# A change to a kernel

A Trainium2 kernel in raw Bass. Each change is traced through the code before it is run; then its result is given, and at the end why.

## The inputs

From the reference program:

~~~python
D_MODEL = 1024
BATCH = 1
SEQ = 256
DEPTH = 2
CHUNK = 64
Q_BLOCK = 128
P_DIM = 256
MLA_HEADS = 8
MLA_NOPE = 64
MLA_ROPE = 32
MLA_V = 64
Q_LORA = 256
KV_LORA = 256
ROPE_BASE = 10000.0
SB_HEADS = 8
SB_DIM = 64
FOX_HEADS = 16
FOX_DIM = 64
D_FF = ((-(-8 * D_MODEL // 3)) + 255) // 256 * 256
DEEPNORM_ALPHA = (2.0 * DEPTH) ** 0.25
DEEPNORM_BETA = (8.0 * DEPTH) ** -0.25
N_EVEN = (DEPTH + 1) // 2
N_ODD = DEPTH // 2
IN_A = Q_LORA + KV_LORA + MLA_ROPE
IN_B = 3 * SB_HEADS * SB_DIM
IN_C = 3 * FOX_HEADS * FOX_DIM + FOX_HEADS
MIX_A = MLA_HEADS * MLA_V + SB_HEADS * SB_DIM
MIX_C = FOX_HEADS * FOX_DIM
DEPTH_2 = 1
D_MIX = D_MODEL
RET_HEADS = 4
RET_DK = 128
RET_DV = 128
RET_CHUNK = 128
NSA_HEADS = 8
NSA_KV_GROUPS = 2
NSA_HPG = NSA_HEADS // NSA_KV_GROUPS
NSA_DH = 64
CMP_LEN = 32
CMP_STRIDE = 16
CMP_HID = 256
SEL_BLOCK = 64
SEL_TOPN = 16
WINDOW = 512
FORCED_SCORE = 1e9
ROPE_THETA = 10000.0
PEER_HEADS = 8
PEER_NKEYS = 128
PEER_TOPK = 16
PEER_DQ = 256
def setup_inputs(seed=0):
    out = dict(first_inputs(seed))
    for name, value in second_inputs(seed + 1).items():
        if name != "x":
            out[name + "_2"] = value
    return out
def setup_inputs(seed=0):
    import zlib
    import numpy as np
    out = dict(_drawn_inputs(seed))
    spreads = {}
    factors = {'a_q_norm': 8.0,
     'a_kv_norm': 8.0,
     'ple_b_gate': 8.0,
     'b_ada_2': 3.448,
     'g_norm_mix_2': 8.0,
     'pe_cmp_k_2': 8.0,
     'pe_cmp_v_2': 8.0,
     'w_cmp_k1_2': 3.569,
     'b_cmp_k1_2': 8.0,
     'w_cmp_k2_2': 3.546,
     'b_cmp_v1_2': 40.966,
     'g_norm_ffn_2': 7.647,
     'g_norm_final_2': 7.789}
    for name, (base, spread) in spreads.items():
        noise = np.random.default_rng([zlib.crc32(name.encode()), seed]).standard_normal(out[name].shape)
        drawn = base * np.exp(spread * noise) if base else spread * noise
        out[name] = __import__('jax').numpy.asarray(drawn.astype(out[name].dtype))
    for name, factor in factors.items():
        out[name] = (out[name] * factor).astype(out[name].dtype)
    return out
~~~

## The kernel

This version passes the check below. Parts that the changes do not touch are left out, as marked.

~~~python
from contextlib import ExitStack
import numpy as np
import concourse.bass as bass
from concourse import mybir
F32 = mybir.dt.float32
F32R = mybir.dt.float32r
U32 = mybir.dt.uint32
ALU = mybir.AluOpType
ACT = mybir.ActivationFunctionType
AX = mybir.AxisListType
ENG = mybir.EngineType
P = 128
# ... lines 13 to 30 left out
PH = 8
TOPK = 16
# ... lines 33 to 76 left out
def build(nc, a, out):
# ... lines 78 to 80 left out
    T, C, V, G = pe.e, act.e, dve.e, pool.e
# ... lines 82 to 116 left out
    s_low = nc.alloc_semaphore("piece_low")
# ... lines 118 to 131 left out
    def split_low(q, i=None, low=V):
        s = 0 if i is None else i * BODY
        slot = q % RING
        low.wait_ge(s_high, s + (q + 1))
        low.tensor_tensor(wl[q % AHEAD][:, :], ring[slot][:, :], wh[q % AHEAD][:, :],
                          ALU.subtract).then_inc(s_low, 1)
    def split(q, i=None, low=V):
        split_high(q, i)
        split_low(q, i, low)
    s_half = nc.alloc_semaphore("first_half_high")
    s_half_low = nc.alloc_semaphore("first_half_low")
    def first_split(q):
# ... lines 144 to 149 left out
        V.tensor_tensor(wl[q][:, HALF:PIECE], ring[q][:, HALF:PIECE], wh[q][:, HALF:PIECE], ALU.subtract).then_inc(s_low, 1)
    def piece_ops(q, s, products):
        if q >= AHEAD or s:
            T.wait_ge(s_low, s + (q + 1))
# ... lines 154 to 156 left out
    held = {"from": None, "late": None}
    def step(products, low=V, hold=False, meantime=None, late=False):
# ... lines 159 to 161 left out
        if hold and held["from"] is None:
            held["from"] = q
        if held["from"] is None:
# ... lines 165 to 167 left out
        if held["from"] is None:
            if late:
                held["late"] = q + AHEAD
            else:
                split_low(q + AHEAD, low=low)
                ada_step()
        return (s_used, q + 1)
    def held_pieces():
        return range(held["from"], pos["q"])
    def issued():
        return [(o.sem, o.n) for o in lanes if o.n] + [used_to_now()]
    def held_over(late=0):
        n = len(held_pieces()) + late
        held["from"] = None
        for _ in range(n):
            ada_step()
    def mm3(o, left, right, start, stop, low=None):
        T.matmul(o, left[0], right[0], start=start, stop=False, skip_group_check=True)
        T.matmul(o, left[0], right[1], start=False, stop=False, skip_group_check=True)
        if low:
            pe.wait(low)
# ... lines 189 to 196 left out
    def two_k(dst, j, nk, left, need, hold=False, by_token=False, meantime=None, late=False):
        def products(h, l):
            ks = (2 * j, 2 * j + 1)
            for a_, b_ in ((0, 0), (0, 1), (1, 0), (1, 1)):
                t, kk = (a_, b_) if by_token else (b_, a_)
                low = None
                if left[0] is xh and ks[kk] == 0 and operand["first"]:
                    pe.wait(operand["first_high"])
                    low = operand["first"]
                else:
                    need(ks[kk])
                if pos["q"] < AHEAD and (t, kk) == (0, 1):
                    T.wait_ge(s_low, pos["q"] + 1)
                k, ts, cs = ks[kk], slice(t * P, (t + 1) * P), slice(kk * HALF, (kk + 1) * HALF)
                last = mm3(dst[t], (left[0][:, k, ts], left[1][:, k, ts]), (h[:, cs], l[:, cs]), k == 0, k == nk - 1, low)
# ... lines 212 to 214 left out
        return step(products, hold=hold, meantime=meantime, late=late)
    def no_need(k):
        pass
    def project(left, nk, dst, width=HALF, need=no_need, hold=False, by_token=False, behind={}, hold_from=None, late=False):
        if width == HALF:
            for j in range(nk // 2):
                done = two_k(dst, j, nk, left, need_x if left[0] is xh else need,
                             hold and 2 * j + 2 == nk or hold_from is not None and j >= hold_from, by_token and 2 * j + 2 == nk, late=late and 2 * j + 4 == nk)
# ... lines 223 to 233 left out
    def feature_piece(dst, low=V):
# ... lines 235 to 240 left out
        return step(products, low)
# ... lines 242 to 256 left out
            dve.wait((ada["sem"][m % 2], 16 * (m // 2 + 1)), ada["cond"])
            ada["done"].append(dve.did(V.tensor_tensor_reduce(
                out=t[:, :], in0=t[:, :], in1=ada["silu_c"][:, :], scale=1.0, scalar=0.0,
                op0=ALU.mult, op1=ALU.add, accum_out=mod[:, m:m + 1])))
        ada["next"] = n + 1
    def keep_running(b, n):
        for _ in range(n):
            T.matmul(b[:, 0:P], ident, iota, start=True, stop=True, skip_group_check=True)
    def turn_halves(src, dst_banks, first, second):
        out = []
        for t, normed in ((0, first), (1, second)):
            for k in range(KD):
                pe.wait(normed[k // 4])
                last = T.transpose(dst_banks[k // 2][:, (k % 2) * S + t * P:(k % 2) * S + (t + 1) * P],
                                   src[:, t, k * P:(k + 1) * P], ident)
                if t == 1 and k % 2:
                    out.append(pe.did(last))
        return out
    def split_banks(banks, turned, gain, bias, tmp, lows):
        operand["ready"] = []
        highs = []
        late = 0 if held["late"] is None else 1
        for j in range(len(banks) + 1):
            if j == 0:
                dve.wait(turned[0])
                g = dve.did(V.tensor_scalar(tmp[:, 0, :], banks[0][:, 0:S], gain(0), bias(0), ALU.mult, ALU.add))
                C.wait_ge(*g)
                g1 = act.did(C.activation(tmp[:, 1, :], banks[0][:, S:2 * S], ACT.Identity, bias=bias(1), scale=gain(1)))
                V.wait_ge(*g)
                h = operand["first_high"] = dve.did(V.tensor_copy(xh[:, 0, :], tmp[:, 0, :]))
                V.wait_ge(*h)
                operand["first"] = dve.did(V.tensor_tensor(xl[:, 0, :], tmp[:, 0, :], xh[:, 0, :], ALU.subtract))
                C.wait_ge(*g1)
                highs.append((act.did(C.activation(xh[:, 1, :], tmp[:, 1, :], ACT.Copy)), None))
            elif j < len(banks):
                k = 2 * j
                dve.wait(turned[j])
                g = dve.did(V.tensor_scalar(tmp[:, k, :], banks[j][:, 0:S], gain(k), bias(k), ALU.mult, ALU.add))
                act.wait(g)
                g = act.did(C.activation(tmp[:, k + 1, :], banks[j][:, S:2 * S], ACT.Identity, bias=bias(k + 1),
                                         scale=gain(k + 1)))
                act.wait(g)
                src = tmp[:, k:k + 2, :]
                highs.append((act.did(C.activation(xh[:, 2 * j:2 * j + 2, :], src, ACT.Copy)), src))
            if j > 0:
                i = j - 1
                hi, src = highs[i]
                V.wait_ge(*hi)
                if i == 0:
                    lo = dve.did(V.tensor_tensor(xl[:, 1, :], tmp[:, 1, :], xh[:, 1, :], ALU.subtract))
                else:
                    lo = dve.did(V.tensor_tensor(xl[:, 2 * i:2 * i + 2, :], src, xh[:, 2 * i:2 * i + 2, :], ALU.subtract))
                operand["ready"].append(lo)
                if i in lows:
                    q = held["from"] + lows.index(i)
                    if held["late"] is not None:
                        V.wait_ge(s_low, held["late"] + 1)
                        held["late"] = None
                    split_low(q + AHEAD)
                    if q + 1 < pos["q"]:
                        split_high(q + 1 + AHEAD)
        held_over(late)
    def rsqrt(dst, src, eps_added):
        pool.wait(eps_added)
        return pool.did(G.tensor_tensor(dst, src, nhalf[:, 0:src.shape[1]], ALU.pow))
    uid = [0]
    def name(s):
        uid[0] += 1
        return f"{s}_{uid[0]}"
    def residual_half(z, st, g, t, y, src):
        V.wait_ge(*y)
        gs = slice(g * HALF, (g + 1) * HALF)
        m = dve.did(V.scalar_tensor_tensor(z[:, t, gs], x[:, t, gs], ALPHA, src[:, :], ALU.mult, ALU.add))
        V.wait_ge(*m)
        return dve.did(V.bn_stats(st[:, t, g, :], z[:, t, gs]))
    def token_scale(st, t, stats_done):
        V.wait_ge(*stats_done)
        m = dve.did(V.bn_aggr(ln_mv[:, t, :], st[:, t, :, :].rearrange("p c s -> p (c s)")))
        V.wait_ge(*m)
        e = dve.did(V.tensor_scalar(ln_var[:, t:t + 1], ln_mv[:, t, 1:2], 1e-5, None, ALU.add))
# ... lines 337 to 347 stand in the diff
        n0 = []
# ... lines 349 to 357 stand in the diff
            n1.append(dve.did(V.tensor_scalar(z[:, 1, gs], z[:, 1, gs], ln_mv[:, 1, 0:1], ln_rstd[:, 1:2],
                                              ALU.subtract, ALU.mult)))
        if -1 in lows:
            split_low(held["from"] + AHEAD)
            split_high(held["from"] + 1 + AHEAD)
        turned = turn_halves(z, turn_banks, n0, n1)
        split_banks(turn_banks, turned, lambda k: vcol(g, k), lambda k: vcol(b, k), xt_f, lows)
    rms = {"sv0": sb(base, "rms_sv0", [P, NT]), "sv": sb(base, "rms_sv", [P, NT]), "rr": sb(base, "rms_rr", [P, NT])}
    def rms_begin(ss, n, squared):
        sv0, src = rms["sv0"], ss[:, :, 0]
        V.wait_ge(*squared)
        if n > 1:
            m = dve.did(V.tensor_reduce(sv0[:, :], ss[:, :, 0:n], AX.X, ALU.add))
            V.wait_ge(*m)
            src = sv0[:, :]
        rms["first"] = dve.did(V.tensor_scalar(sv0[:, :], src, 1.0 / D, 1e-6, ALU.mult, ALU.add))
        rms["powers"] = {}
    def rms_token(ss, n, t, squared):
        V.wait_ge(*rms["first"])
        V.wait_ge(*squared)
        e = dve.did(V.scalar_tensor_tensor(rms["sv"][:, t:t + 1], ss[:, t, n:n + 1], 1.0 / D, rms["sv0"][:, t:t + 1],
                                           ALU.mult, ALU.add))
        G.wait_ge(*e)
        rms["powers"][t] = pool.did(G.tensor_tensor(rms["rr"][:, t:t + 1], rms["sv"][:, t:t + 1], nhalf[:, 0:1], ALU.pow))
    def x_block(t, g, r):
        gs = slice(g * HALF, (g + 1) * HALF)
        m = dve.did(V.tensor_tensor(x[:, t, gs], z[:, t, gs], rows[:, r, gs], ALU.mult))
        V.wait_ge(*m)
        return dve.did(V.tensor_tensor(x[:, t, gs], x[:, t, gs], rows[:, r + 1, gs], ALU.add))
    def rope(dst, src, cos, sin, h, d, scope_tiles, ready, free=None):
        ta, tb = scope_tiles
        hd = d // 2
        cb = cos.unsqueeze(1).broadcast_to([P, h, d])
        s1 = sin[:, 0:hd].unsqueeze(1).broadcast_to([P, h, hd])
        s2 = sin[:, hd:d].unsqueeze(1).broadcast_to([P, h, hd])
        tav = ta[:, 0:h * d].rearrange("p (h d) -> p h d", h=h)
        tbv = tb[:, 0:h * d].rearrange("p (h d) -> p h d", h=h)
        dve.wait(*ready, free)
        V.tensor_tensor(tav, src, cb, ALU.mult)
        V.tensor_tensor(tbv[:, :, 0:hd], src[:, :, hd:d], s1, ALU.mult)
        m = dve.did(V.tensor_tensor(tbv[:, :, hd:d], src[:, :, 0:hd], s2, ALU.mult))
        pool.wait(m)
        return pool.did(G.tensor_tensor(dst, tav, tbv, ALU.add)), m
    def values(o_banks, col, dv, w, v):
        T.matmul(o_banks[0][:, col:col + dv], w[:, 0:P], v[0], start=True, stop=True, skip_group_check=True)
        T.matmul(o_banks[1][:, col:col + dv], w[:, P:2 * P], v[0], start=True, stop=False, skip_group_check=True)
        return T.matmul(o_banks[1][:, col:col + dv], w[:, 2 * P:3 * P], v[1], start=False, stop=True,
                        skip_group_check=True)
    def head_region(b, h):
        return b[:, (h // 2 % 2) * S:(h // 2 % 2 + 1) * S]
    def apart(v, ts, lo=0, n=None):
        return v[:, ts, lo * P:(v.shape[2] if n is None else (lo + n) * P)].rearrange("p t (h d) -> p t h d", d=P)[:, :, :, 0:DH]
    def zero_between(v):
        return pool.did(G.memset(v[:, :, :].rearrange("p t (h d) -> p (t h) d", d=P)[:, :, DH:P], 0.0))
    def value_pair(v, s, h):
        c0 = h * P - (h % 2) * DH
        return v[:, s, c0:c0 + P]
    def values_T(o, w, v, first=True, last=True):
        T.matmul(o, v[0], w[:, 0:S], start=first, stop=False, skip_group_check=True)
        return T.matmul(o[:, P:S], v[1], w[:, S:384], start=False, stop=last, skip_group_check=True)
    def new_operand():
        operand["ready"] = [None] * (KD // 2)
        operand["first"] = None
    def deliver(j, b, done):
        src = b[:, :].rearrange("p (a t) -> p a t", a=2)
        act.wait(done)
        hi = act.did(C.activation(xh[:, 2 * j:2 * j + 2, :], src, ACT.Copy))
        dve.wait(hi)
        operand["ready"][j] = dve.did(V.tensor_tensor(xl[:, 2 * j:2 * j + 2, :], src, xh[:, 2 * j:2 * j + 2, :],
                                                      ALU.subtract))
    def softmax_stream(units, mask, scale, scores, turns, outs, taken, give, masked, fill, opened=None, closing=None,
                       same_step=False, between=None):
        n = name("ss")
        scope = ExitStack()
        sc = [sb(scope, f"{n}_s{i}", [P, 384]) for i in range(2)]
        pr = [sb(scope, f"{n}_p{i}", [P, 384]) for i in range(3)]
        pt = [sb(scope, f"{n}_t{i}", [P, 384]) for i in range(2)]
        nm = sb(scope, f"{n}_m", [P, len(units), NT])
        sums = sb(scope, f"{n}_sum", [P, len(units), NT])
        rec = sb(scope, f"{n}_rec", [P, len(units), NT])
# ... lines 438 to 453 left out
        for st in range(len(units) + 3):
# ... lines 455 to 552 left out
    with sp.Fori(1, pieces // RING) as i:
        for u in range(RING):
            sp.wait_ge(s_low, RING * i + (u - RING + 1))
            load_piece(u, RING * i + u)
    for q in range(pieces - pieces % RING, pieces):
        sp.wait_ge(s_low, q - RING + 1)
# ... lines 559 to 583 left out
    def mixer_a():
# ... lines 585 to 738 left out
        out_first = held["from"]
        held["from"] = None
# ... lines 741 to 754 left out
        def sb_softplus(h):
            V.wait_ge(*scored[h])
            dve.wait(ln)
            s1 = dve.did(V.scalar_tensor_tensor(lz[:, h, :], zb[h % 2][:, 0:384], 0.0, lz[:, h, :], ALU.max, ALU.add))
            V.wait_ge(*s1)
# ... lines 760 to 781 left out
        def fill(st):
# ... lines 783 to 787 left out
            if 3 <= st < 6:
                split(out_first + st - 3 + AHEAD, low=G)
# ... lines 790 to 804 left out
        V.wait_ge(s_low, out_first + 3 + AHEAD)
# ... lines 806 to 943 left out
    def ffn(st, scope, layer):
# ... lines 945 to 963 left out
        def products_side_by_side():
            T.wait_ge(s_low, q0 + 2)
# ... lines 966 to 1067 left out
        y = project((hh, hl), KF, sums[2:4], need=gated_in, hold=True, by_token=True, behind=behind, late=True)
# ... lines 1069 to 1075 left out
    def ple(scope, layer, p_in, product0, ss):
# ... lines 1077 to 1145 left out
        if layer == 0:
            split_high(held["from"] + AHEAD)
            gated(1, 0, first_token["done"])
            gated(1, 1, y1)
            split_high(held["from"] + 1 + AHEAD)
# ... lines 1151 to 1153 left out
            for q in held_pieces():
                split_low(q + AHEAD)
# ... lines 1156 to 1176 left out
        st = sb(scope, f"stats_mix{layer}", [P, NT, 2, 6])
# ... lines 1178 to 1201 left out
        st = sb(scope, f"stats{layer}", [P, NT, 2, 6])
# ... lines 1203 to 1217 left out
    def rms_operand(which, src, banks, dst, tmp):
# ... lines 1219 to 1223 left out
        split_high(held["from"] + AHEAD)
# ... lines 1225 to 1859 left out
    def lead_tile(u, i):
        n = 0 if i is None else i * BODY
        down(q0 + u, n, u, n, first=i is None and u < 3)
        split(q0 + u + AHEAD, i, low=G)
# ... lines 1864 to 1869 left out
    def feature_pair(dst):
        q = pos["q"]
        T.wait_ge(s_low, q + 2)
# ... lines 1873 to 1891 left out
    for st in range(2 * PH + 3):
# ... lines 1893 to 1895 left out
        elif 2 <= ph < 2 * PH:
            pe.wait(moved.get(ph - 3))
            if ph == 2:
                G.wait_ge(s_low, pos["q"] + AHEAD)
            y = feature_piece(QB[ph % 3][:, 0:S], low=G)
# ... lines 1901 to 1940 left out
    TV = carve(NT * PH, TOPK)
# ... lines 1942 to 1965 left out
    also = bank[0][:, 0:S]
# ... lines 1967 to 2003 left out
    s1 = dve.did(V.tensor_tensor(W3, TV, TV[:, :, 0:1].broadcast_to([P, NT * PH, TOPK]), ALU.subtract))
    act.wait(s1)
# ... lines 2006 to 2103 left out
    V.wait_ge(s_low, q1 + AHEAD)
# ... lines 2105 to 2153 left out
    def parts(u, n, used, s, last=False):
        if used is not None:
            V.wait_ge(s_used, s + used)
        high, low = two_parts(u, last)
        V.tensor_copy(high, tile_row(u, n)).then_inc(s_parts, 1)
        V.wait_ge(s_parts, n * 2 + (2 * u + 1))
        V.tensor_tensor(low, tile_row(u, n), high, ALU.subtract).then_inc(s_parts, 1)
    summed_up = {}
    def up(q, s, u, n, last=False):
        T.wait_ge(s_parts, n * 2 + (2 * u + 2))
        plain = isinstance(n, int)
        high, low = two_parts(u, last)
        def products(h, l):
            for t in range(NT):
                ts = slice(t * P, (t + 1) * P)
                for g in range(2):
                    gs = slice(g * HALF, (g + 1) * HALF)
                    last = mm3(bank[2 * g + t][:, :], (high[:, ts], low[:, ts]), (h[:, gs], l[:, gs]),
# ... lines 2172 to 2205 left out
    def last_up(q, u, t, g, first, last):
        if first:
            T.wait_ge(s_parts, 2 * u + 2)
            T.wait_ge(s_low, q + 1)
        high, low = two_parts(u, True)
        h, l = wh[q % AHEAD], wl[q % AHEAD]
        ts, gs = slice(t * P, (t + 1) * P), slice(g * HALF, (g + 1) * HALF)
        done = mm3(bank[2 * g + t][:, :], (high[:, ts], low[:, ts]), (h[:, gs], l[:, gs]), False, u == NE - 1)
# ... lines 2214 to 2244 left out
    G.wait_ge(s_low, pieces - RING + 1)
# ... lines 2246 to 2434 left out
~~~

## The check

Each version is built for the chip and then run in the instruction-level simulator with its race detector on. The run must end, and the outputs must be finite and agree with the reference within bounds. A version can fail by a data race, a semaphore race, a deadlock, NaN or inf, wrong values, a read of memory that it has not written, or a refusal by the build. The simulator fills memory that was never written with NaN and refuses most reads of bytes that still belong to an earlier tile.

## Change 1, to the kernel above

~~~diff
--- before.py
+++ after.py
@@ -337,11 +337,15 @@
         G.wait_ge(*e)
         return pool.did(G.tensor_tensor(ln_rstd[:, t:t + 1], ln_var[:, t:t + 1], nhalf[:, 0:1], ALU.pow))
     def layer_norm(z, st, first, y, src, turn_banks, g, b, lows, meanwhile=None):
+        if held["late"] is not None:
+            G.wait_ge(s_low, held["late"])
+            split_low(held["late"], low=G)
         r0 = token_scale(st, 0, residual_half(z, st, 1, 0, first, src[0]))
         split_high(held["from"] + AHEAD)
         if meanwhile:
             meanwhile()
         s1 = residual_half(z, st, 1, 1, y, src[1])
+        r1 = None if held["late"] is None else token_scale(st, 1, s1)
         V.wait_ge(*r0)
         nb = dve.did(V.scalar_tensor_tensor(ln_nbias[:, :], ln_mv[:, 0, 0:1], -1.0, ln_rstd[:, 0:1], ALU.mult, ALU.mult))
         C.wait_ge(*nb)
@@ -349,9 +353,7 @@
         for gs in (slice(0, HALF), slice(HALF, D)):
             n0.append(act.did(C.activation(z[:, 0, gs], z[:, 0, gs], ACT.Identity, bias=ln_nbias[:, 0:1],
                                            scale=ln_rstd[:, 0:1])))
-        r1 = token_scale(st, 1, s1)
-        if held["late"] is not None:
-            split_low(held["late"], low=G)
+        r1 = r1 or token_scale(st, 1, s1)
         V.wait_ge(*r1)
         n1 = []
         for gs in (slice(0, HALF), slice(HALF, D)):
~~~

### Trace

1. The diff, in order.
   - Hunk 1a: at the head of `layer_norm`, when `held["late"]` is set, `G.wait_ge(s_low, held["late"])` and `split_low(held["late"], low=G)` are issued. They touch `wl`, `wh`, `ring`, `s_high` and `s_low`.
   - Hunk 1b: with `late` set, token 1's `token_scale(st, 1, s1)` comes before `nb`. It touches `ln_mv[:,1]`, `ln_var[:,1]` and `ln_rstd[:,1]`.
   - Hunk 2: the old `token_scale` and old low split are removed; `r1 = r1 or token_scale(st, 1, s1)` remains.

2. Which piece is `late`? `project` passes `late=... 2 * j + 4 == nk` and `hold and 2 * j + 2 == nk`. Let the second-last step be piece q. Then `held["late"] = q + AHEAD` and its `split_low` is skipped. The last step sets `held["from"] = q + 1`. All lows up to q + AHEAD - 1 = late - 1 were issued earlier. With sample numbers q = 40 and AHEAD = 4, late = 44 and lows 0..43 are issued, so `s_low` reaches 44 from them alone. The added wait for 44 is met without piece 44.

3. Can a different increment meet that wait? Low 45 is `split_low(held["from"] + AHEAD)`. In `split_banks` it follows `V.wait_ge(s_low, held["late"] + 1)`, hence 45, hence after G's increment. G's increment follows value 44. The chain is 44 by earlier lows, 45 by G, 46 by V, each ordered by a wait. The branch `if -1 in lows` issues low 45 on V without naming `s_low`; the `lows` arguments of the callers are left out. In that branch V has waited on `r1`, and G's low now stands ahead of `r1` on G, where formerly it stood behind. The change does not loosen this branch.

4. Did the old position supply an order that is now lost? Formerly G had waited on `e` of token 1, behind `y`, so all matmuls of the projection had ended. Now the low may run while the last piece is still multiplied. It writes `wl[44 % 4]` = slot 0, the slot of piece 40. The last step, piece 41, reads slot 1, so it does not collide. Piece 40's matmuls read both `wh[0]` and `wl[0]`.

5. What holds the write back from piece 40's matmuls? `split_low` issues `low.wait_ge(s_high, s + (q + 1))`, so `s_high` >= 45. The high split of 44 overwrites `wh[0]`, so it too must follow piece 40's use. Its body is left out, but `split_low` on V inside `step` carries only this same wait right after a step, with no `y` wait, and has the same slot to protect. The required order is therefore carried by `s_high`. The subtraction also reads `ring[44 % RING]` after the high split read it, so the loaded data is covered.

6. Does G stall for ever? G needs `s_low` 44, from lows earlier in issue order, and `s_high` 45, from a split belonging to the step of piece 40. That needs T to finish piece 40, whose `wl[0]` low 40 was issued long before. None of these needs `r0`, which now sits behind the low on G. V reaches `V.wait_ge(*r0)` only after its older lows. Every edge points backward in issue order, so no cycle arises.

7. Does moving `token_scale` early disturb token 0? V's order becomes residual (1,1), `V.wait_ge(*s1)`, `bn_aggr` into `ln_mv[:,1,:]`, a wait, `ln_var[:,1:2]`, then `V.wait_ge(*r0)` and `nb` reading `ln_mv[:,0,0:1]` and `ln_rstd[:,0:1]`. The columns are disjoint. `st[:,1]` has both halves: `s1` is the half-1 statistics, and the half-0 ones come from work issued earlier, as before. V already waited for `y` in `residual_half` ahead of `r0`, so no new dependence is added.

8. Is `r1` defined on both paths? With late set, `pool.did` returns the pair unpacked by `V.wait_ge(*r1)`; a pair is truthy, so `or` does not repeat the scale. With late None, `r1` is computed at the old place. `held["late"]` is still non-None for `split_banks`, which counts `late = 1`, waits 45 and clears it.

9. Is the operand legal for G? `G.tensor_tensor` subtract over SBUF tiles is the operation that ran on G before. The Trainium skill's GPSIMD page warns that one Pool instruction's output is not fenced against other cores. The next Pool op, `ALU.pow`, reads `ln_var` from V and `nhalf`, none of the low's bytes.

10. Weighing: the riskiest access is the earlier write of `wl[late % AHEAD]`, closed by the `s_high` wait in `split_low`; the increments are ordered by the new G wait and V's `late + 1` wait. No fault was met, and the forecast is a pass, with residual doubt over the omitted `split_high` and caller lines.

Verdict before the run: it passes the check (chance of passing: 87 in 100).

### Result

The version passed the check.

## Why change 1 passed

A near version failed with a semaphore race:

~~~text
SemaphoreRace: Pool (I-3027) increments semaphore 108:piece_low from 96 to 97 and is not ordered after SP (I-15778)'s wait for it >= 95, which can be met by DVE (I-2974) (incremented it to 95) and also by this update: on hardware the wait may pass after either.
~~~

From that version to this one:

~~~diff
--- before.py
+++ after.py
@@ -339,4 +339,5 @@
     def layer_norm(z, st, first, y, src, turn_banks, g, b, lows, meanwhile=None):
         if held["late"] is not None:
+            G.wait_ge(s_low, held["late"])
             split_low(held["late"], low=G)
         r0 = token_scale(st, 0, residual_half(z, st, 1, 0, first, src[0]))
~~~

The fragile place is the early `split_low(held["late"], low=G)`, which adds 1 to `s_low` from Pool while Vector is still adding its own. SP waits on the same semaphore before reloading a ring slot: `sp.wait_ge(s_low, q - RING + 1)`. Such a wait means that a particular piece's low part is finished, so an increment that it does not count must be ordered after the wait or after the increments that it counts.

The near version lacked only `G.wait_ge(s_low, held["late"])`. Its message has Pool raising `piece_low` from 96 to 97, so the late piece is 96. Nothing ordered that update after SP's wait for 95, or after DVE's increment to 95, which was meant to satisfy it. With 94 counted, Pool's early update would also give 95. The `low.wait_ge(s_high, ...)` inside `split_low` did not supply the order, as the message shows.

With the line, Pool issues its subtraction only once `s_low` is 96, after increments 95 and 96. A wait for 95 can then no longer be met by Pool's update. The message names the order after the wait; order after the increments that the wait counts, which this line gives, is enough too. Before the change, the low stood behind token 1's `G.wait_ge(*e)`, and `e` comes from Vector after its earlier lows. The near version was not run on a chip; the likely harm is a ring slot reloaded while a low part still reads it.

The trace in hindsight. The forecast was right. Step 3 decided it: the chain "44 by earlier lows, 45 by G, 46 by V" is the order that the new wait gives, and the 96 to 97 in the near version's message is G's step with real numbers. Step 3 never named the SP waits on `s_low`, which are what the near version broke. Steps 5 and 6 rested on the left-out body of `split_high`, and step 7 on left-out callers for the half-0 statistics of token 1. The pass settles, for the simulator only, the doubts about slot reuse, the `-1 in lows` branch and a possible stall.

To carry over. When an increment of a shared counting semaphore moves earlier or to another engine, check every wait on that semaphore, a loader's included, and find the line that keeps the new increment behind each wait that does not count it, or behind the increments which that wait counts.
